# A change to a kernel

A Trainium2 kernel in raw Bass. Each change is traced through the code before it is run; then its result is given, and at the end why.

## The inputs

From the reference program:

~~~python
D_MODEL = 1024
BATCH = 1
SEQ = 512
DEPTH = 2
DEC_BATCH = 8
DEC_SEQ = 1
PAST_LEN = 512
PAGE_SIZE = 128
N_EVEN = (DEPTH + 1) // 2
N_ODD = DEPTH // 2
POOL_WIDTH = D_MODEL // 2
POOL_WINDOWS = (2, 4, 8, 16)
POOL_GROUP = POOL_WIDTH // len(POOL_WINDOWS)
POOL_BUF = max(POOL_WINDOWS) - 1
DIFF_HEADS = 4
DIFF_HALF = 64
DIFF_HEAD_DIM = 2 * DIFF_HALF
DIFF_WIDTH = DIFF_HEADS * DIFF_HEAD_DIM
Q_BLOCK = 128
EVEN_IN = POOL_WIDTH + 3 * DIFF_WIDTH
EVEN_MIX = POOL_WIDTH + DIFF_WIDTH
REL_BUCKETS = 32
REL_MAX_DIST = 128
GDN_HEADS = 8
GDN_DK = 128
GDN_DV = 128
GDN_CONV = 4
GDN_CHUNK = 64
GDN_QKV = GDN_HEADS * (2 * GDN_DK + GDN_DV)
ODD_IN = GDN_QKV + GDN_HEADS * GDN_DV + 2 * GDN_HEADS
D_FF = -(-8 * D_MODEL // (3 * 256)) * 256
EPS = 1e-6
kernel_name = 'hybrid_pool_diffattn_gdn_decode_step'
~~~

The reference program's inputs, by name, type and shape:

~~~text
x_prompt: float32 [1, 512, 1024]
x_sample: float32 [8, 1, 1024]
cache_k: float32 [40, 1, 128, 4, 128]
cache_v: float32 [40, 1, 128, 4, 128]
page_table: int32 [8, 4]
state_pool: float32 [1, 8, 15, 512]
state_conv: float32 [1, 8, 3, 3072]
state_delta: float32 [1, 8, 8, 128, 128]
norm_mix: float32 [2, 1024]
norm_ffn: float32 [2, 1024]
norm_final: float32 [1024]
rel_bias: float32 [32, 4]
w_in_even: float32 [1, 1024, 2048]
pool_w: float32 [1, 4, 128, 128]
pool_scale: float32 [1, 512]
lambda_q1: float32 [1, 64]
lambda_k1: float32 [1, 64]
lambda_q2: float32 [1, 64]
lambda_k2: float32 [1, 64]
subln_w: float32 [1, 128]
w_out_even: float32 [1, 1024, 1024]
w_in_odd: float32 [1, 1024, 4112]
conv_w: float32 [1, 4, 3072]
a_log: float32 [1, 8]
dt_bias: float32 [1, 8]
o_norm: float32 [1, 128]
w_out_odd: float32 [1, 1024, 1024]
w_gate_up: float32 [2, 1024, 5632]
w_down: float32 [2, 2816, 1024]
~~~

## The kernel

This version passes the check below. Parts that the changes do not touch are left out, as marked.

~~~python
import concourse.bass as bass
from concourse import mybir
from contextlib import ExitStack
D, SEQ, NDEC, PAST, PAGE = 1024, 512, 8, 512, 128
T = SEQ + NDEC
CH = T // 2
KD = D // 128
H0, HALF = 4, 64
PW = (2, 4, 8, 16)
DFF = 2816
KF = DFF // 128
HG = 8
# ... lines 13 to 47 left out
def hybrid_trunk(nc, xT, w_in0, w_out0, w_gu, w_dn, w_in1, w_out1, params, convw, wab, gates, cache_k, cache_v, pages,
# ... lines 49 to 52 left out
    MUL, ADD, SUB, MAX, MIN = ALU.mult, ALU.add, ALU.subtract, ALU.max, ALU.min
    ctx = ExitStack()
    with ctx:
        def sb(name, shape, dt=f32):
            return ctx.enter_context(nc.sbuf_tensor(name, shape, dt))
        def sem(name):
            return ctx.enter_context(nc.semaphore(name))
# ... lines 60 to 69 left out
        ident = sb("ident", [128, 128])
        ones = sb("ones", [128, 128])
# ... lines 72 to 74 left out
        pt = sb("pt", [1, NDEC * NPG], i32)
        ARENA = 30936
        arena = sb("arena", [128, ARENA])
        P = ctx.enter_context(nc.psum_tensor("P", [128, 8, 512], f32))
# ... lines 79 to 98 left out
        ext = a0(4 * NDEC * 16).rearrange("p (g b t) -> p g b t", g=4, b=NDEC)
        extsum = a0(4 * NDEC).rearrange("p (g b) -> p g b", g=4)
# ... lines 101 to 135 left out
        ors = [sq[:, i, 0:SEQ] for i in range(2)]
        sqd = comb
        a2 = carver()
        qkvc = a2(6 * T).rearrange("p (s a t) -> p s a t", s=2, a=3)
        sz = a2(2 * T).rearrange("p (s t) -> p s t", s=2)
        oh1 = a2(2 * T).rearrange("p (s t) -> p s t", s=2)
        mix1 = a2(KD * T)
        mh1 = mix1[:, 0:KD * T // 2].bitcast(f16).rearrange("p (a t) -> p a t", t=T)
        ml1 = mix1[:, KD * T // 2:].bitcast(f16).rearrange("p (a t) -> p a t", t=T)
        pre = a2(2 * 524).rearrange("p (s t) -> p s t", s=2)
        rs2 = a2(2 * T).rearrange("p (s t) -> p s t", s=2)
        ors1 = a2(T)
        yn1 = a2(T)
        sall = a2(HG * 128).rearrange("p (h n) -> p h n", h=HG)
        sping = a2(2 * 128).rearrange("p (s n) -> p s n", s=2)
        rest = a2(18 * 512)
        tail = a2(24 * 11).rearrange("p (a t) -> p a t", t=11)
        cext = a2(24 * NDEC * 4).rearrange("p (a b t) -> p a b t", a=24, b=NDEC)
        cw = a2(96).rearrange("p (i a) -> p i a", i=4)
        msk = a2(6 * 128).rearrange("p (m n) -> p m n", m=6)
        rows = a2(T)
        tokm = a2(4 * 40).rearrange("p (c n) -> p c n", c=4)
        selb = a2(2 * 2 * 128).rearrange("p (s m n) -> p s m n", s=2, m=2)
        gD, bD = (a2(64).rearrange("p (h b) -> p h b", h=HG) for _ in range(2))
        gate = a2(8)
        d4, kd4 = a2(4), a2(4)
        dS = a2(2 * 1024).rearrange("p (s n) -> p s n", s=2)
        um = a2(512)
# ... lines 164 to 169 stand in the diff
        ctmp = a2(24).rearrange("p (a b) -> p a b", a=3)
        (et, ets_nf_u, gamB, kbg_w, nt_z, At, dd, ddt, off1, off2, off3, d2_8, dt2_x, ya, yb, Kd, Kp, bV) = (
            rest[:, i * 512:(i + 1) * 512] for i in range(18))
        offs = (off1, off2, off3)
        rowt = rest[:, 0:4 * T].rearrange("p (s t) -> p s t", s=4)
        wabf = rest[:, 4 * T:4 * T + 320]
        wabh, wabl = (rest[:, 4 * T + 320 + 160 * i:4 * T + 480 + 160 * i].bitcast(f16).rearrange(
            "p (k n) -> p k n", k=KD) for i in range(2))
        a1 = carver()
        fh = a1(KF * T, f16).rearrange("p (a t) -> p a t", t=T)
        fl = a1(KF * T, f16).rearrange("p (a t) -> p a t", t=T)
        gt = a1(2 * T).rearrange("p (a t) -> p a t", t=T)
        ut = a1(2 * T).rearrange("p (a t) -> p a t", t=T)
        gu = a1(2 * T).rearrange("p (a t) -> p a t", t=T)
        yf = arena[:, 2 * KF * T // 2:2 * KF * T // 2 + KD * T].rearrange("p (a t) -> p a t", t=T)
        scratch = nc.dram_tensor("bias_scratch", (4, 128 * SKEW), f32).ap()
        x_in, x2_in, c_in = sem("x_in"), sem("x2_in"), sem("c_in")
        kv_in = [sem(f"kv_in{i}") for i in range(NKV)]
        w_in = [sem(f"w_in{i}") for i in range(2)]
        consts = sem("consts")
        hi_ready, lo_ready = sem("hi_ready"), sem("lo_ready")
        mm_done, pm_free = sem("mm_done"), sem("pm_free")
        z_hi, z_lo, sq_ready, ssq_ready, stat_ready = (sem("z_hi"), sem("z_lo"),
                                                                sem("sq_ready"), sem("ssq_ready"), sem("stat_ready"))
        ln_done, rstd_ready = sem("ln_done"), sem("rstd_ready")
        silu_done, prod_done, f_hi, f_lo = sem("silu_done"), sem("prod_done"), sem("f_hi"), sem("f_lo")
        outs, dve_step, pool_step, act_step = sem("outs"), sem("dve_step"), sem("pool_step"), sem("act_step")
        y_dve, h_half, sq_half, stat_half = sem("y_dve"), sem("h_half"), sem("sq_half"), sem("stat_half")
        tabB_ready, strip_ps, strip_ready, strip_out, bias_in = (sem("tabB_ready"), sem("strip_ps"),
                                                                 sem("strip_ready"), sem("strip_out"), sem("bias_in"))
        lam_pr, lam_ps, lam_ready = sem("lam_pr"), sem("lam_ps"), sem("lam_ready")
        vt_ps, vt_done = sem("vt_ps"), sem("vt_done")
        dq_ready, s_ready, s_read, nm_ready, exp_done, a_ready = (sem("dq_ready"), sem("s_ready"), sem("s_read"),
                                                                    sem("nm_ready"), sem("exp_done"), sem("a_ready"))
        at_ps, at_done, pv_done, o_evac = sem("at_ps"), sem("at_done"), sem("pv_done"), sem("o_evac")
        kv_used, dp_ready, comb_ready, ad_ps, ad_done = (sem("kv_used"), sem("dp_ready"),
                                                         sem("comb_ready"), sem("ad_ps"), sem("ad_done"))
        dec_o, ssq0_ready, qp_ready = sem("dec_o"), sem("ssq0_ready"), sem("qp_ready")
        d_ready, pool_ps, m_hi, m_lo = sem("d_ready"), sem("pool_ps"), sem("m_hi"), sem("m_lo")
        osq, ostat, oln, ors_ready, yn_ready, n_hi, n_lo = (sem("osq"), sem("ostat"), sem("oln"), sem("ors_ready"),
                                                            sem("yn_ready"), sem("n_hi"), sem("n_lo"))
        dsq, dstat, dln, drs_ready = sem("dsq"), sem("dstat"), sem("dln"), sem("drs_ready")
        dext = sem("dext")
        l1_in, l1_free, ab_split, ab_ps, ab_step, rows_ready, tok_ps, tok_done = (
            sem("l1_in"), sem("l1_free"), sem("ab_split"), sem("ab_ps"), sem("ab_step"), sem("rows_ready"),
            sem("tok_ps"), sem("tok_done"))
        conv_done, tail_done, convd_done, csilu = (sem("conv_done"), sem("tail_done"), sem("convd_done"),
                                                   sem("csilu"))
        nsq, nstat, nln, nrs, nq = sem("nsq"), sem("nstat"), sem("nln"), sem("nrs"), sem("nq")
        head_done = {e: sem(f"head_{e}") for e in HEAD_TILES}
        S = {n: head_done[e] for e, tiles in HEAD_TILES.items() for n in tiles}
        def G(name, n):
            e = next(e for e, tiles in HEAD_TILES.items() if name in tiles)
            at = [i for i, t in enumerate(HEAD_TILES[e]) if t == name]
            h, i = divmod(n - 1, len(at))
# ... lines 225 to 232 stand in the diff
        block = ctx.enter_context(nc.Block())
        def bh(i):
            return divmod(i, H0)
        def apad_slots(g):
            return bass.AP(tensor=apad[g].tensor, offset=apad[g].offset, ap=[apad[g].ap[0], [36, NDEC], [1, H0]])
        def paired(ap):
            return ap.rearrange("p (c n) -> p c n", c=2)
        @block.sync
        def _(sp):
            def weights(src, u, j, index, words):
                if not isinstance(u, int) or u >= 2:
                    sp.wait_ge(hi_ready, u - 1)
                    sp.wait_ge(lo_ready, u - 1)
                sp.dma_start(stage[:, j, 0:words], src[index].rearrange("a p n -> (a p) n")
                             if not isinstance(index, int) else src[index]).then_inc(w_in[j], 16)
            def stream(src, name, skip=0, until=None):
                base = FIRST_UNIT[name]
                n, words = [(c, w) for a, c, _, w in PHASES if a == name][0]
                with sp.Fori(skip // 2, (until or n) // 2) as i:
                    for j in range(2):
                        weights(src, base + 2 * i + j, j, bass.ds(2 * i + j, 1), words)
            def load_kv(n):
                src, b, s = (cache_k, n, n % NKV) if n < NDEC else (cache_v, n - NDEC, n % NKV)
                if n >= NKV:
                    sp.wait_ge(kv_used, n - NKV + 1)
                for g in range(NPG):
                    i = b * NPG + g
                    page = sp.value_load(pt[0:1, i:i + 1], min_val=0, max_val=cache_k.shape[0] - 1)
# ... lines 261 to 303 left out
            for n in range(11, 2 * NDEC):
# ... lines 305 to 317 left out
            for h in range(2):
                sp.dma_start(dS[:, h, :], delta_state[h]).then_inc(st_in[h], 16)
# ... lines 320 to 325 left out
            for h in range(HG):
# ... lines 327 to 331 left out
                sp.wait_ge(snew, h + 1)
                sp.dma_start(o_ds[h], dS[:, h % 2, :]).then_inc(st_out[h % 2], 16)
                if h + 2 < HG:
                    sp.wait_ge(st_out[h % 2], 16 * (h // 2 + 1))
                    sp.dma_start(dS[:, h % 2, :], delta_state[h + 2]).then_inc(st_in[h % 2], 16)
# ... lines 337 to 349 left out
            for j in range(2):
                sp.wait_ge(st_out[j], 16 * NDEC // 2)
        @block.gpsimd
        def _(pool):
            steps = [0]
            def link(ins):
                steps[0] += 1
                ins.then_inc(pool_step, 1)
                pool.wait_ge(pool_step, steps[0])
            link(nc.gpsimd.memset(ident[:, :], 0.0))
            link(nc.gpsimd.affine_select(out=ident[:, :], in_=ident[:, :], compare_op=ALU.not_equal, fill=1.0, base=0,
                                         pattern=[[-1, 128]], channel_multiplier=1))
            nc.gpsimd.memset(ones[:, :], 1.0)
# ... lines 363 to 376 left out
            link(nc.gpsimd.tensor_tensor(selg, ident[:, 0:32], ident[:, 32:64], ADD))
            for g in range(2, NPG):
                link(nc.gpsimd.tensor_tensor(selg, selg, ident[:, 32 * g:32 * g + 32], ADD))
# ... lines 380 to 402 left out
                    src = dst
                if i >= 1:
                    pool.wait_ge(pool_ps, i)
                link(nc.gpsimd.tensor_scalar(dT[:, 0:SEQ], src[:, 16:], 1.0 / w, None, MUL))
                link(nc.gpsimd.tensor_tensor(dT[:, 0:w - 1], src[:, 16:15 + w], inv[:, 0:w - 1], MUL))
                link(nc.gpsimd.tensor_tensor(dT[:, 0:SEQ], dT[:, 0:SEQ], upad[:, g, 16:16 + SEQ], SUB))
                pool.wait_ge(dext, i + 1)
                link(nc.gpsimd.tensor_scalar(dT[:, SEQ:T], extsum[:, g, :], 1.0 / w, None, MUL))
                nc.gpsimd.tensor_tensor(dT[:, SEQ:T], dT[:, SEQ:T], ext[:, g, :, 15], SUB).then_inc(d_ready, 1)
            sum_squares(1)
            def ffn_up(layer):
                name = f"gu{layer}"
                def body(i):
                    t = FIRST_TILE[name] + 4 * i
                    f = 2 * (11 * layer + i)
                    for j in range(2):
                        pool.wait_ge(silu_done, f + j + 1)
                        pool.wait_ge(pm_free, t + 2 + j + 1)
                        nc.gpsimd.tensor_tensor(gu[:, j, :], gt[:, j, :], ut[:, j, :], MUL).then_inc(prod_done, 1)
                    for j in range(2):
                        pool.wait_ge(f_hi, f + j + 1)
                        nc.gpsimd.tensor_tensor(fl[:, bass.ds(2 * i + j, 1), :], gu[:, j:j + 1, :],
                                                fh[:, bass.ds(2 * i + j, 1), :], SUB).then_inc(f_lo, 1)
                    pool.wait_ge(f_lo, f + 2)
                with pool.Fori(0, 11) as i:
                    body(i)
            ffn_up(0)
            sum_squares(2)
# ... lines 431 to 436 stand in the diff
            pool.wait_ge(l1_in, 16 * 5)
            def tail_of(h, kind):
                pool.wait_ge(pm_free, FIRST_TILE["in1"] + 4 * h + kind + 1)
                nc.gpsimd.tensor_copy(tail[:, 8 * kind + h, :], pre[:, (3 * h + kind) % 2, SEQ:SEQ + 11]
                                      ).then_inc(tail_done, 1)
            def decode_conv(h, kinds):
                n = len(kinds)
                pool.wait_ge(tail_done, 3 * h + kinds[-1] + 1)
                a = slice(8 * kinds[0] + h, 8 * kinds[-1] + h + 1, 8)
                link(nc.gpsimd.tensor_copy(cext[:, a, :, 3], tail[:, a, 3:11]))
                dst = qkvc[:, h % 2, kinds[0]:kinds[-1] + 1, SEQ:]
                for i in range(4):
                    wt = cw[:, i, a].unsqueeze(2).to_broadcast([128, n, NDEC])
                    link(nc.gpsimd.tensor_tensor(dst if i == 0 else ctmp[:, 0:n, :], cext[:, a, :, i], wt, MUL))
                    if i > 0:
                        link(nc.gpsimd.tensor_tensor(dst, dst, ctmp[:, 0:n, :], ADD))
                pool.nop().then_inc(convd_done, 1)
            def square(h, kind):
                pool.wait_ge(csilu, 3 * h + kind + 1)
                if h >= 1:
                    pool.wait_ge(nstat, 2 * h)
                x = qkvc[:, h % 2, kind, :]
                nc.gpsimd.tensor_tensor(sq[:, kind, :], x, x, MUL).then_inc(nsq, 1)
            def normalize(h, kind):
                pool.wait_ge(nrs, 2 * h + kind + 1)
                x = qkvc[:, h % 2, kind, :]
                nc.gpsimd.tensor_tensor(x, x, rs2[:, kind, :], MUL).then_inc(nq, 1)
            def select_head(h):
                if h >= 2:
                    pool.wait_ge(*G("gb_ps", h - 1))
                nc.gpsimd.tensor_copy(selb[0:40, h % 2, 0, :], ident[0:40, h:h + 1].to_broadcast([40, 128]))
                nc.gpsimd.tensor_copy(selb[0:40, h % 2, 1, :], ident[0:40, 32 + h:33 + h].to_broadcast([40, 128])
                                      ).then_inc(S["selb"], 1)
            def gate_out(h):
                pool.wait_ge(yo, h + 1)
                pool.wait_ge(zsilu, h + 1)
                nc.gpsimd.tensor_tensor(yn1, yn1, sz[:, h % 2, :], MUL).then_inc(yz, 1)
            def gate_lo(h):
                pool.wait_ge(m1_hi, h + 1)
                nc.gpsimd.tensor_tensor(ml1[:, h, :], yn1, mh1[:, h, :], SUB).then_inc(m1_lo, 1)
            def two(ap):
                return ap.rearrange("p (t x) -> p t x", t=2)
            tail_of(0, 0)
            tail_of(0, 1)
            decode_conv(0, (0, 1))
            square(0, 0)
            square(0, 1)
            tail_of(0, 2)
            decode_conv(0, (2,))
            select_head(0)
            normalize(0, 0)
            normalize(0, 1)
            def four(ap):
                return ap.rearrange("p (c n) -> p c n", c=4)
            def mask(i):
                return msk[:, i, :].unsqueeze(1).to_broadcast([128, 4, 128])
            for h in range(HG):
                p, n = h + 1, h - 1
                q, k = qkvc[:, h % 2, 0, :], qkvc[:, h % 2, 1, :]
                pool.wait_ge(nq, 2 * h + 2)
# ... lines 497 to 502 stand in the diff
                pool.wait_ge(*G("ets", h + 1))
                nc.gpsimd.tensor_tensor(four(et), four(et), mask(0), MUL).then_inc(S["eti"], 1)
                pool.wait_ge(*G("gam", h + 1))
                pool.wait_ge(*G("kk_ps", h + 1))
                nc.gpsimd.tensor_tensor(kbg_w, kbg_w, gamB, MUL).then_inc(S["kbg"], 1)
                pool.wait_ge(*G("nf", h + 1))
                for l in range(3):
                    nc.gpsimd.tensor_tensor(four(offs[l]), four(ets_nf_u), mask(3 + l), MUL).then_inc(S["om"], 1)
                if n >= 0:
                    gate_out(n)
                pool.wait_ge(*G("qk_ps", h + 1))
                nc.gpsimd.tensor_tensor(q[:, 0:SEQ], q[:, 0:SEQ], gamB, MUL).then_inc(S["qd"], 1)
                if n >= 0:
                    gate_lo(n)
                if p < HG:
                    tail_of(p, 0)
                    tail_of(p, 1)
                pool.wait_ge(kqs_ps, h + 1)
                pool.wait_ge(*G("gd", h + 1))
                v = dS[:, h % 2, :].rearrange("p (b n) -> p b n", b=NDEC)
                nc.gpsimd.tensor_tensor(v, v, gD[:, h, :].unsqueeze(2).to_broadcast([128, NDEC, 128]), MUL
                                        ).then_inc(sdec, 1)
                if p < HG:
                    decode_conv(p, (0, 1))
                    select_head(p)
                    tail_of(p, 2)
                    square(p, 0)
                    square(p, 1)
# ... lines 531 to 539 left out
        def _(act):
            def split_hi(u, j, words):
                act.wait_ge(w_in[j], 16)
                nc.scalar.activation(wh[:, j, 0:words], stage[:, j, 0:words], ACT.Copy, scale=WS).then_inc(hi_ready, 1)
            def next_split(name, i, j):
# ... lines 545 to 550 left out
                nc.scalar.activation(wh[:, j, 0:words], stage[:, j, 0:words], ACT.Copy, scale=WS).then_inc(hi_ready, 1)
# ... lines 552 to 555 left out
            def norm_tile(b, k, name):
                act.wait_ge(pm_free, FIRST_TILE[name] + k + 1)
                if b < 4:
                    nc.scalar.activation(zh[:, k, :], hT[:, k, :], ACT.Copy,
                                         scale=par[:, NORM[b] + k:NORM[b] + k + 1]).then_inc(z_hi, 1)
                else:
                    nc.scalar.activation(yf[:, k, :], hT[:, k, :], ACT.Copy, scale=par[:, P_FIN + k:P_FIN + k + 1]
# ... lines 563 to 574 left out
            def split_in(u):
                act.wait_ge(w_in[u % 2], 16 * (u // 2 + 1))
                act.wait_ge(mm_done, 2 * u - 2)
                nc.scalar.activation(wh[:, u % 2, 0:WORDS[u]], stage[:, u % 2, 0:WORDS[u]], ACT.Copy, scale=WS
                                     ).then_inc(hi_ready, 1)
            for half in range(2):
                act.wait_ge(*((x_in, 32) if half == 0 else (x2_in, 16)))
                for k in range(4 * half, 4 * half + 4):
                    nc.scalar.activation(zh[:, k, :], hT[:, k, :], ACT.Copy, scale=par[:, NORM[0] + k:NORM[0] + k + 1]
# ... lines 584 to 592 left out
            def strip(h):
                act.wait_ge(strip_ps, h + 1)
                nc.scalar.activation(strips[:, h, :].rearrange("p (c n) -> p c n", c=2),
                                     P[:, 6:8, 0:NB // 2] if h % 2 == 0 else P[:, 4:6, 0:NB // 2], ACT.Copy
# ... lines 597 to 612 left out
            def value_tokens(pair, bank):
                for c in range(2):
                    act.wait_ge(vt_ps, 2 * pair + c + 1)
                    nc.scalar.activation(vtok[:, 2 * c:2 * c + 2, 256 * pair:256 * pair + 256], paired(P[:, bank + c, :]),
                                         ACT.Copy).then_inc(vt_done, 1)
            def head_out(h):
                act.wait_ge(pv_done, 4 * h + 4)
                nc.scalar.activation(oT[:, h, 0:SEQ], P[:, 7, :], ACT.Copy).then_inc(o_evac, 1)
# ... lines 621 to 630 left out
            def mix_hi(h):
                act.wait_ge(yn_ready, h + 1)
                act.wait_ge(kv_used, NDEC)
                nc.scalar.activation(mh[:, 4 + h, 0:SEQ], oT[:, h, 0:SEQ], ACT.Copy).then_inc(n_hi, 1)
            def pool_hi(i):
                act.wait_ge(pool_ps, i + 1)
                nc.scalar.activation(paired(mh[:, GROUPS[i], :]), P[:, 0:2, 0:CH], ACT.Copy,
# ... lines 638 to 648 left out
            for s in range(16):
                h, qt = divmod(s, 4)
# ... lines 651 to 659 left out
                if s == 14:
                    act.wait_ge(kv_used, 2 * NDEC)
                    nc.scalar.activation(td[:, 0:512], P[:, 2, :], ACT.Copy).then_inc(ad_done, 1)
# ... lines 663 to 665 left out
                nc.scalar.activation(aT[:, 0:w], P[:, 6, 0:w], ACT.Copy).then_inc(at_done, 1)
# ... lines 667 to 676 left out
                if s == 9:
                    act.wait_ge(ad_ps, 1)
                    act.wait_ge(consts, 2)
                    nc.scalar.activation(aD, P[:, 3, 128:160], ACT.Copy)
                    for g in range(NPG):
                        ins = nc.scalar.activation(
                            apad_slots(g), P[:, 3, 32 * g:32 * g + 32].rearrange("p (b h) -> p b h", b=NDEC), ACT.Copy)
# ... lines 684 to 693 left out
            nc.scalar.activation(mh[:, 4:8, SEQ:], oT[:, :, SEQ:], ACT.Copy).then_inc(n_hi, 1)
            head_factor(3)
            act.wait_ge(yn_ready, 5)
            nc.scalar.activation(mh[:, 7, 0:SEQ], oT[:, 3, 0:SEQ], ACT.Copy).then_inc(n_hi, 1)
# ... lines 698 to 704 left out
            def ffn_up(layer):
                name = f"gu{layer}"
                act.preload_act_table(ACT.Silu)
                def body(i):
# ... lines 709 to 714 left out
                    for j in range(2):
                        act.wait_ge(prod_done, f + j + 1)
                        nc.scalar.activation(fh[:, bass.ds(2 * i + j, 1), :], gu[:, j:j + 1, :], ACT.Copy
# ... lines 718 to 727 left out
            nc.scalar.activation(wabh.rearrange("p k n -> p (k n)"), wabf, ACT.Copy, scale=WS).then_inc(ab_split, 1)
# ... lines 729 to 733 left out
            nc.scalar.activation(rowt[0:8, 1, :], rowt[0:8, 1, :], ACT.Ln, bias=ones[0:8, 0:1]).then_inc(ab_step, 1)
# ... lines 735 to 743 left out
            def silu_qk(h):
                act.wait_ge(convd_done, 2 * h + 1)
                for kind in range(2):
                    act.wait_ge(conv_done, 12 * h + 4 * kind + 4)
                    x = qkvc[:, h % 2, kind, :]
                    nc.scalar.activation(x, x, ACT.Silu).then_inc(csilu, 1)
            def silu_vz(h):
                act.wait_ge(pm_free, FIRST_TILE["in1"] + 4 * h + 4)
                nc.scalar.activation(sz[:, h % 2, :], sz[:, h % 2, :], ACT.Silu).then_inc(zsilu, 1)
                act.wait_ge(convd_done, 2 * h + 2)
                act.wait_ge(conv_done, 12 * h + 12)
                nc.scalar.activation(qkvc[:, h % 2, 2, :], qkvc[:, h % 2, 2, :], ACT.Silu).then_inc(csilu, 1)
            def head_square(h):
                act.wait_ge(*G("o", h + 1))
                act.wait_ge(du, h + 1)
# ... lines 759 to 768 left out
            def head_hi(h):
                act.wait_ge(yz, h + 1)
                nc.scalar.activation(mh1[:, h, :], yn1, ACT.Copy).then_inc(m1_hi, 1)
# ... lines 772 to 778 left out
            nc.scalar.activation(tokm, P[:, 6, 0:160].rearrange("p (c n) -> p c n", c=4), ACT.Copy
                                 ).then_inc(tok_done, 1)
            def evac(dst, bank, ready, name, h):
                act.wait_ge(*G(ready, h + 1))
                nc.scalar.activation(dst, P[:, bank, :], ACT.Copy).then_inc(S[name], 1)
            for h in range(HG):
                p, n = h + 1, h - 1
                act.wait_ge(*G("gb_ps", h + 1))
                nc.scalar.activation(gamB, P[:, 2, :], ACT.Exp).then_inc(S["gam"], 1)
                nc.scalar.activation(gD[:, h, :], P[:, 7, 0:8], ACT.Exp).then_inc(S["gd"], 1)
                if n >= 0:
                    head_factor(n)
                act.wait_ge(*G("ex", h + 1))
                nc.scalar.activation(et, et, ACT.Exp).then_inc(S["et"], 1)
                nc.scalar.activation(kd4, d4, ACT.Exp).then_inc(S["kd4"], 1)
                act.preload_act_table(ACT.Silu)
                next_split("in1", h, 1)
                silu_vz(h)
                act.wait_ge(*G("d", h + 1))
                evac(ets_nf_u, 6, "n_ps", "nf", h)
                act.wait_ge(*G("tk_ps", h + 1))
                act.wait_ge(*G("kd4", h + 1))
                for c in range(4):
                    ins = nc.scalar.activation(Kd[:, c * 128:(c + 1) * 128], P[:, 7, c * 128:(c + 1) * 128], ACT.Copy,
                                               scale=kd4[:, c:c + 1])
                ins.then_inc(S["kd"], 1)
                evac(d2_8, 2, "d2_ps", "d2", h)
                evac(dd, 6, "d4_ps", "d4", h)
                act.wait_ge(*G("y1", h + 1))
                evac(ddt, 7, "dt4_ps", "dt4", h)
                act.wait_ge(*G("tv_ps", h + 1))
                for c in range(4):
                    ins = nc.scalar.activation(bV[:, c * 128:(c + 1) * 128], P[:, 5, c * 128:(c + 1) * 128], ACT.Copy,
                                               scale=tokm[:, c, 32 + h:33 + h])
                ins.then_inc(S["bv"], 1)
# ... lines 814 to 819 stand in the diff
                    if l == 0:
# ... lines 821 to 830 stand in the diff
                if p < HG:
                    silu_qk(p)
                act.preload_act_table_set("natural_log_exp_and_others")
                if p < HG:
                    norm_l2(p, 0)
                act.wait_ge(*G("o_ps", h + 1))
                if h >= 2:
                    act.wait_ge(yo, h - 1)
                nc.scalar.activation(oh1[:, h % 2, 0:SEQ], P[:, 7, :], ACT.Copy).then_inc(S["o"], 1)
                if p < HG:
                    norm_l2(p, 1)
                head_square(h)
            head_factor(HG - 1)
            head_hi(HG - 1)
            project_out("out1", 3)
            ffn_up(1)
            name = "dn1"
            for i in range(4):
                for j in range(2):
                    if 2 * i + j < KD - 1:
                        norm_tile(4, 2 * i + j, name)
                    next_split(name, i, j)
            act.wait_ge(ssq_ready, 3 * KD + 6)
            for c in range(2):
                act.wait_ge(h_half, c + 1)
                nc.scalar.activation(sq[:, 1, c * CH:(c + 1) * CH], hT[:, KD - 1, c * CH:(c + 1) * CH], ACT.Square
                                     ).then_inc(sq_half, 1)
            nc.scalar.activation(yf[:, KD - 1, :], hT[:, KD - 1, :], ACT.Copy, scale=par[:, P_FIN + KD - 1:P_FIN + KD]
                                 ).then_inc(z_hi, 1)
# ... lines 860 to 866 left out
        def _(dve):
            steps = [0]
            def link(ins):
                steps[0] += 1
                ins.then_inc(dve_step, 1)
                dve.wait_ge(dve_step, steps[0])
# ... lines 873 to 929 left out
            def maximum(s):
                h, qt = divmod(s, 4)
# ... lines 932 to 967 left out
            def decode_maximum():
                dve.wait_ge(kv_used, NDEC)
# ... lines 970 to 973 left out
            def decode_weights():
# ... lines 975 to 979 left out
                nc.vector.tensor_scalar(pnew, ones[:, :], td[:, PAST:PAST + 1], None, MUL)
# ... lines 981 to 993 left out
            def decode_out():
                dve.wait_ge(ad_done, 1)
                link(nc.vector.tensor_tensor(vn.rearrange("p (b h) -> p b h", b=NDEC),
                                             aD.rearrange("p (b h) -> p b h", b=NDEC),
# ... lines 998 to 1113 left out
            def convolve(h, kind, i):
                a, e = 8 * kind + h, 3 * h + kind
                x, c = pre[:, e % 2, :], qkvc[:, h % 2, kind, 0:SEQ]
# ... lines 1117 to 1132 left out
            for c in range(4):
                nc.vector.tensor_tensor_scan(rows[0:8, c * 128:(c + 1) * 128], ones[0:8, :],
                                             rowt[0:8, 2, c * 128:(c + 1) * 128], 0.0, MUL, ADD)
            nc.vector.tensor_copy(rows[0:8, SEQ:], rowt[0:8, 2, SEQ:])
            leave(0, 3)
            link(nc.vector.tensor_scalar(rowt[32:40, 1, :], rowt[32:40, 1, :], 1.0, None, ADD))
            nc.vector.reciprocal(rows[32:40, :], rowt[32:40, 1, :]).then_inc(rows_ready, 1)
            next_split("in1", 0, 0)
            def split_quarter(u, j, c):
                q = slice(c * UQ, (c + 1) * UQ)
                dve.wait_ge(hi_ready, u + 1)
                ins = nc.vector.scalar_tensor_tensor(out=wl[:, j, q], in0=stage[:, j, q], scalar=WS,
                                                     in1=wh[:, j, q], op0=MUL, op1=SUB)
                if c == 3:
                    ins.then_inc(lo_ready, 1)
            def four(ap):
                return ap.rearrange("p (c n) -> p c n", c=4)
            def mask(i):
                return msk[:, i, :].unsqueeze(1).to_broadcast([128, 4, 128])
            def add(dst, bank, src, ready, name, count, op=ADD):
                dve.wait_ge(*G(ready, count))
                if op == ADD:
                    nc.vector.tensor_tensor(dst, P[:, bank, :], src, ADD).then_inc(S[name], 1)
                else:
                    nc.vector.tensor_tensor(dst, src, P[:, bank, :], SUB).then_inc(S[name], 1)
            def head_scale(h):
                dve.wait_ge(o1rs, h + 1)
                if h >= 1:
                    dve.wait_ge(m1_lo, h)
                nc.vector.scalar_tensor_tensor(out=yn1, in0=oh1[:, h % 2, :], scalar=par[:, P_ONORM:P_ONORM + 1],
                                               in1=ors1, op0=MUL, op1=MUL).then_inc(yo, 1)
# ... lines 1164 to 1179 stand in the diff
                nc.vector.tensor_tensor(um[0:36, :].rearrange("p (b n) -> p b n", b=4),
                                        urow[0:36, :].unsqueeze(1).to_broadcast([36, 4, 128]),
                                        pick[0:36, :].unsqueeze(2).to_broadcast([36, 4, 128]), MUL
                                        ).then_inc(um_s, 1)
            def decode_state(h):
                dve.wait_ge(outer_ps, h + 1)
                dve.wait_ge(sdec, h + 1)
                v = dS[:, h % 2, :].rearrange("p (c n) -> p c n", c=2)
                nc.vector.tensor_tensor(v, P[:, 2:4, :], v, ADD).then_inc(snew, 1)
            dve.wait_ge(tok_done, 1)
            for h in range(HG):
                p, n = h + 1, h - 1
                k = qkvc[:, h % 2, 1, 0:SEQ]
                dve.wait_ge(*G("gd", h + 1))
                for c in range(4):
                    nc.vector.tensor_scalar(et[:, c * 128:(c + 1) * 128], P[:, 2, c * 128:(c + 1) * 128],
                                            tokm[:, c, h:h + 1], 0.0, SUB, MIN)
                nc.vector.tensor_tensor(d4, P[:, 2, :].rearrange("p (c n) -> p c n", c=4)[:, :, 127],
                                        tokm[:, :, h], SUB).then_inc(S["ex"], 1)
                nc.vector.tensor_copy(bD[:, h, :], P[:, 7, 8:16]).then_inc(S["bd"], 1)
                dve.wait_ge(nq, 2 * h + 2)
                nc.vector.tensor_tensor(kbg_w, P[:, 3, :], k, MUL).then_inc(S["kb"], 1)
                for i in range(4):
                    convolve(h, 2, i)
                dve.wait_ge(*G("ets", h + 1))
                dve.wait_ge(*G("kk_ps", h + 1))
                nc.vector.tensor_tensor(nt_z, P[:, 4, :], ets_nf_u, MUL).then_inc(S["nt"], 1)
                dve.wait_ge(*G("nt", h + 1))
                nc.vector.tensor_tensor(four(ddt), four(nt_z), mask(2), MUL).then_inc(S["dt"], 1)
# ... lines 1209 to 1218 left out
                nc.vector.scalar_tensor_tensor(out=four(ya), in0=four(ddt), scalar=-1.0,
                                               in1=ident[:, :].unsqueeze(1).to_broadcast([128, 4, 128]),
# ... lines 1221 to 1308 left out
        def _(pe):
# ... lines 1310 to 1382 left out
            def last_strips():
# ... lines 1384 to 1387 left out
                nc.tensor.matmul(P[:, 6, 0:2], ones[0:64, :], lpr[0:64, :], start=True, stop=True).then_inc(lam_ps, 1)
            def scores(s):
                h, qt = divmod(s, 4)
# ... lines 1391 to 1411 left out
            def value_tokens(pair, bank):
                for c in range(4):
                    for h in range(2):
                        mm = nc.tensor.transpose(P[:, bank + c // 2, 256 * (c % 2) + 128 * h:256 * (c % 2) + 128 * h + 128],
                                                 qkv[:, 8 + 2 * pair + h, c * 128:(c + 1) * 128], ident[:, :])
                    if c % 2:
                        mm.then_inc(vt_ps, 1)
            def fill_in(t, ks):
                u, n = divmod(t, 2)
# ... lines 1421 to 1430 left out
            def decode_scores(b):
                if b == 0:
                    pe.wait_ge(qp_ready, 1)
                if b == NDEC - 1:
# ... lines 1435 to 1438 left out
                    nc.tensor.matmul(P[:, 3, 0:1], qk2, ones[:, 0:1], start=False, stop=True)
                pe.wait_ge(kv_in[b % NKV], 16 * NPG * (b // NKV + 1))
                for h in range(H0):
                    mm = nc.tensor.matmul(P[32 * h:32 * h + 32, 2, :], qpad[:, 256 * h + 32 * b:256 * h + 32 * b + 32],
                                          kv[:, b % NKV, :, h * 128:(h + 1) * 128], start=False, stop=(b == NDEC - 1))
# ... lines 1444 to 1451 left out
            def decode_values(b):
                n = NDEC + b
# ... lines 1454 to 1456 left out
                for g in range(NPG):
                    mm = nc.tensor.matmul(P[32 * g:32 * g + 32, 2, :], apad[g][:, b * 32:b * 32 + 32],
                                          kv[:, n % NKV, g, :], start=(b == 0), stop=(b == NDEC - 1))
# ... lines 1460 to 1476 left out
            def turn_weights(s):
# ... lines 1478 to 1480 left out
                for c in range(s % 4 + 1):
                    mm = nc.tensor.transpose(P[:, 6, c * 128:(c + 1) * 128], am[:, c * 128:(c + 1) * 128], ident[:, :])
                mm.then_inc(at_ps, 1)
            def attend(s):
                h, qt = divmod(s, 4)
# ... lines 1486 to 1600 left out
            def stat_l2(h, kind):
# ... lines 1602 to 1604 left out
                for c in range(2):
                    mm = nc.tensor.matmul(stat[:, c, :], ones[:, :], sq[:, kind, c * CH:(c + 1) * CH],
# ... lines 1607 to 1614 left out
            def project_part(h, part):
                kind, k = divmod(part, KD)
# ... lines 1617 to 1633 left out
            def turn(bank, src, name):
                for c in range(4):
                    cc = slice(c * 128, (c + 1) * 128)
                    mm = nc.tensor.transpose(P[:, bank, cc], src[:, cc], ident[:, :])
# ... lines 1638 to 1644 left out
            for c in range(4):
                mm = nc.tensor.transpose(P[:, 6, 40 * c:40 * c + 40], rows[0:40, c * 128:(c + 1) * 128],
                                         ident[0:40, 0:40])
# ... lines 1648 to 1657 left out
            for h in range(HG):
                q, k, v = (qkvc[:, h % 2, i, 0:SEQ] for i in range(3))
# ... lines 1660 to 1690 left out
                turn(7, k, "tk_ps")
                fill(3)
                ready(h, "nt")
                turn(6, nt_z, "n_ps")
                fill(2)
                ready(h, "kbg")
                turn(4, kbg_w, "tkb_ps")
                fill(1)
                ready(h, "d", "dt", "gam")
                chunks(2, ddt, dd, "d2_ps")
                chunks(3, dd, ddt, "dt2_ps")
                fill(3)
                ready(h, "d2", "dt2", "nf", "kd")
                chunks(6, dt2_x, d2_8, "d4_ps")
                chunks(7, d2_8, dt2_x, "dt4_ps")
                ready(h, "y1")
                chunks(2, d2_8, ya, "y2_ps")
                ready(h, "at")
                pe.wait_ge(csilu, 3 * h + 3)
                turn(5, v, "tv_ps")
                fill(3)
                ready(h, "d4", "dt4", "y2", "kp")
                chunks(3, ddt, dd, "d8_ps")
                chunks(4, dd, yb, "y3_ps")
                fill(2)
                ready(h, "d8", "y3")
                chunks(6, d2_8, ya, "y4_ps")
                fill(3)
# ... lines 1719 to 1728 stand in the diff
                    pe.wait_ge(*G("xt", 4 * h + l + 1))
                    turn(5, src, "x_ps")
# ... lines 1731 to 1736 stand in the diff
                            mm = nc.tensor.matmul(P[:, 2 + c, :], krow[32 * c:32 * c + 4, :],
                                                  um[32 * c:32 * c + 4, :], start=True, stop=True)
                        mm.then_inc(outer_ps, 1)
                    pe.wait_ge(*G("x", 3 * h + l + 1))
                    pe.wait_ge(*G("z", 3 * h + l + 1))
                    chunks(6, dt2_x, nt_z, "v_ps")
                    fill(1)
# ... lines 1744 to 1750 stand in the diff
                chunks(5, ya, bV, "u_ps")
                fill(1)
                pe.wait_ge(snew, h + 1)
                for c in range(4):
                    cc = slice(c * 128, (c + 1) * 128)
                    s_prev = sping[:, (c - 1) % 2, :]
                    if c == 1:
                        ready(h, "w", "qd")
                    if c > 0:
                        pe.wait_ge(*G("s", 4 * h + c))
                        nc.tensor.matmul(P[:, 2, cc], kbg_w[:, cc], s_prev, start=True, stop=True
                                         ).then_inc(S["ws_ps"], 1)
                        nc.tensor.matmul(P[:, 7, cc], s_prev, q[:, cc], start=True, stop=False)
                    if c == 1:
                        fill(1)
                    elif c > 1 and h + 1 < HG:
                        stat_l2(h + 1, c - 2)
                    pe.wait_ge(*G("u", 4 * h + c + 1))
                    nc.tensor.matmul(P[:, 3, cc], Kd[:, cc], ets_nf_u[:, cc], start=True, stop=True
                                     ).then_inc(S["ds_ps"], 1)
                    mm = nc.tensor.matmul(P[:, 7, cc], ets_nf_u[:, cc], At[:, cc], start=(c == 0), stop=True)
                    if c == 0:
                        fill(1)
                mm.then_inc(S["o_ps"], 1)
                fill(4)
            def out1_mid():
                pe.wait_ge(*G("s", 4 * HG))
                stat_head(HG - 1)
# ... lines 1779 to 1796 left out
def kernel(**inputs):
# ... lines 1798 to 1832 left out
    arrays = {
# ... lines 1834 to 1847 left out
        "pool_state": np.pad(a["state_pool"][0].reshape(NDEC, 15, 4, 128).transpose(3, 2, 0, 1),
                             ((0, 0), (0, 0), (0, 0), (0, 1))),
        "conv_state": np.pad(a["state_conv"][0].reshape(NDEC, 3, 24, 128).transpose(3, 2, 0, 1),
                             ((0, 0), (0, 0), (0, 0), (0, 1))),
        "delta_state": np.ascontiguousarray(a["state_delta"][0].transpose(1, 2, 0, 3)).reshape(HG, 128, NDEC * 128),
# ... lines 1853 to 1860 left out
    outs = {"o_y": (128, KD, T), "o_k": (128, 4, T), "o_v": (128, 4, T), "o_pp": (128, 4, 15),
            "o_ps": (128, 4, NDEC, 16), "o_ct": (128, 24, 11), "o_cs": (128, 24, NDEC, 4),
            "o_dp": (128, HG, 128), "o_ds": (HG, 128, NDEC * 128)}
# ... lines 1864 to 1870 left out
    return (feat["o_y"][None, :SEQ], feat["o_y"][SEQ:, None], k[None, None, :SEQ], v[None, None, :SEQ],
            k[SEQ:, None, None], v[SEQ:, None, None],
            r["o_pp"].transpose(2, 1, 0).reshape(1, 1, 15, 512),
            r["o_ps"][:, :, :, 1:].transpose(2, 3, 1, 0).reshape(1, NDEC, 15, 512),
            r["o_ct"][:, :, :3].transpose(2, 1, 0).reshape(1, 1, 3, 3072),
            r["o_cs"][:, :, :, 1:].transpose(2, 3, 1, 0).reshape(1, NDEC, 3, 3072),
            r["o_dp"].transpose(1, 0, 2)[None, None],
            r["o_ds"].reshape(HG, 128, NDEC, 128).transpose(2, 0, 1, 3)[None])
~~~

## The check

Each version is built for the chip and then run in the instruction-level simulator with its race detector on. The run must end, and the outputs must be finite and agree with the reference within bounds. A version can fail by a data race, a semaphore race, a deadlock, NaN or inf, wrong values, a read of memory that it has not written, or a refusal by the build. The simulator fills memory that was never written with NaN and refuses most reads of bytes that still belong to an earlier tile.

## Change 1, to the kernel above

~~~diff
--- before.py
+++ after.py
@@ -164,6 +164,7 @@
         krow, urow = a2(128), a2(128)
         kpad, upadd = a2(64), a2(64)
         od, t8, qkp = a2(8), a2(8), a2(8)
+        qkpad, kqr = a2(256), a2(256)
         ud = upadd.rearrange("p (t x) -> p t x", t=2)[:, :, 0:4]
         kd2 = kpad.rearrange("p (t x) -> p t x", t=2)[:, :, 0:4]
         pick = a2(4)
@@ -225,8 +226,8 @@
             return head_done[e], len(HEAD_TILES[e]) * h + at[i] + 1
         st_in = [sem(f"st_in{i}") for i in range(2)]
         st_out = [sem(f"st_out{i}") for i in range(2)]
-        dprep, kqs_ps, du, du_ps, krow_s, urow_s, um_s, outer_ps, sdec, snew, zsilu = (
-            sem("dprep"), sem("kqs_ps"), sem("du"), sem("du_ps"), sem("krow_s"),
+        dprep, kqt_ps, kqr_s, kqs_ps, du, du_ps, krow_s, urow_s, um_s, outer_ps, sdec, snew, zsilu = (
+            sem("dprep"), sem("kqt_ps"), sem("kqr_s"), sem("kqs_ps"), sem("du"), sem("du_ps"), sem("krow_s"),
             sem("urow_s"), sem("um_s"), sem("outer_ps"), sem("sdec"), sem("snew"), sem("zsilu"))
         o1sq, o1stat, o1ln, o1rs, yo, yz, m1_hi, m1_lo = (sem("o1sq"), sem("o1stat"), sem("o1ln"), sem("o1rs"),
                                                           sem("yo"), sem("yz"), sem("m1_hi"), sem("m1_lo"))
@@ -431,6 +432,7 @@
             pool.wait_ge(pm_free, FIRST_TILE["in1"])
             nc.gpsimd.memset(rows[0:40, :], 0.0)
             nc.gpsimd.memset(kpad, 0.0)
+            nc.gpsimd.memset(qkpad, 0.0)
             nc.gpsimd.memset(upadd, 0.0)
             link(nc.gpsimd.tensor_tensor(pick[0:36, :], ident[0:36, 0:4], ident[0:36, 32:36], ADD))
             nc.gpsimd.memset(pre[:, :, 0:3], 0.0).then_inc(l1_free, 1)
@@ -497,6 +499,8 @@
                 if h >= 1:
                     pool.wait_ge(kqs_ps, h)
                 nc.gpsimd.tensor_copy(kd2, two(k[:, SEQ:]))
+                nc.gpsimd.tensor_copy(qkpad.rearrange("p (b x) -> p b x", b=NDEC)[:, :, 0:2],
+                                      qkvc[:, h % 2, 0:2, SEQ:].rearrange("p m b -> p b m"))
                 nc.gpsimd.tensor_tensor(qkp, q[:, SEQ:], k[:, SEQ:], MUL).then_inc(dprep, 1)
                 pool.wait_ge(*G("et", h + 1))
                 nc.gpsimd.tensor_tensor(four(ets_nf_u), four(et), mask(1), MUL).then_inc(S["ets"], 1)
@@ -814,6 +818,8 @@
                 evac(d2_8, 3, "d8_ps", "d8", h)
                 if n >= 0:
                     head_hi(n)
+                act.wait_ge(kqs_ps, h + 1)
+                nc.scalar.activation(kqr, P[:, 4, 0:256], ACT.Copy).then_inc(kqr_s, 1)
                 for l in range(3):
                     act.wait_ge(*G("x_ps", 3 * h + l + 1))
                     nc.scalar.activation(dt2_x, P[:, 5, :], ACT.Copy).then_inc(S["x"], 1)
@@ -821,10 +827,10 @@
                         act.wait_ge(kqs_ps, h + 1)
                         if h >= 1:
                             act.wait_ge(outer_ps, h)
-                        nc.scalar.activation(krow[0:36, :], P[0:36, 4, 32:160], ACT.Copy).then_inc(krow_s, 1)
+                        nc.scalar.activation(krow[0:36, :], P[0:36, 4, 264:392], ACT.Copy).then_inc(krow_s, 1)
                     if l == 1:
                         act.wait_ge(du_ps, h + 1)
-                        nc.scalar.activation(urow[0:36, :], P[0:36, 4, 160:288], ACT.Copy).then_inc(urow_s, 1)
+                        nc.scalar.activation(urow[0:36, :], P[0:36, 4, 264:392], ACT.Copy).then_inc(urow_s, 1)
                 if p < HG:
                     next_split("in1", p, 0)
                 evac(kbg_w, 4, "w_ps", "w", h)
@@ -1164,16 +1170,16 @@
             def two(ap):
                 return ap.rearrange("p (t x) -> p t x", t=2)
             def decode_update(h):
-                dve.wait_ge(kqs_ps, h + 1)
+                dve.wait_ge(kqt_ps, h + 1)
                 dve.wait_ge(krow_s, h + 1)
                 dve.wait_ge(csilu, 3 * h + 3)
-                kqS = P[:, 4, 0:16].rearrange("p (b m) -> p b m", m=2)
+                kqS = P[:, 4, 0:256].rearrange("p (b x) -> p b x", b=NDEC)
                 g = gD[:, h, :]
                 nc.vector.tensor_tensor(od, kqS[:, :, 0], g, MUL)
                 link(nc.vector.tensor_tensor(t8, kqS[:, :, 1], g, MUL))
                 link(nc.vector.tensor_tensor(t8, qkvc[:, h % 2, 2, SEQ:], t8, SUB))
                 link(nc.vector.tensor_tensor(ud, two(t8), two(bD[:, h, :]), MUL))
-                link(nc.vector.tensor_tensor(two(t8), ud, two(P[:, 4, 16:24]), MUL))
+                link(nc.vector.tensor_tensor(two(t8), ud, two(P[:, 4, 256:264]), MUL))
                 nc.vector.tensor_tensor(oh1[:, h % 2, SEQ:], od, t8, ADD).then_inc(du, 1)
             def decode_rows(h):
                 dve.wait_ge(urow_s, h + 1)
@@ -1719,10 +1725,11 @@
                 pe.wait_ge(st_in[h % 2], 16 * (h // 2 + 1))
                 pe.wait_ge(dprep, h + 1)
                 for b in range(NDEC):
-                    nc.tensor.matmul(P[:, 4, 2 * b:2 * b + 2], dS[:, h % 2, b * 128:(b + 1) * 128],
-                                     qkvc[:, h % 2, 0:2, SEQ + b], start=True, stop=True)
-                nc.tensor.matmul(P[:, 4, 16:24], ones[:, :], qkp, start=True, stop=True)
-                nc.tensor.transpose(P[0:36, 4, 32:160], kpad[:, 0:36], ident[:, :]).then_inc(kqs_ps, 1)
+                    i, t = divmod(b, 4)
+                    nc.tensor.matmul(P[32 * t:32 * t + 32, 4, 128 * i:128 * i + 128], qkpad[:, 32 * b:32 * b + 32],
+                                     dS[:, h % 2, b * 128:(b + 1) * 128], start=True, stop=True)
+                nc.tensor.matmul(P[:, 4, 256:264], ones[:, :], qkp, start=True, stop=True)
+                nc.tensor.transpose(P[0:36, 4, 264:392], kpad[:, 0:36], ident[:, :]).then_inc(kqs_ps, 1)
                 ready(h, "bv")
                 for l in range(3):
                     src = yb if l % 2 == 0 else ya
@@ -1731,6 +1738,12 @@
                     pe.wait_ge(*G("om", 3 * h + l + 1))
                     chunks(7, offs[l], src, "z_ps")
                     fill(1)
+                    if l == 0:
+                        pe.wait_ge(kqr_s, h + 1)
+                        for i in range(2):
+                            mm = nc.tensor.transpose(P[:, 4, 128 * i:128 * i + 128], kqr[:, 128 * i:128 * i + 128],
+                                                     ident[:, :])
+                        mm.then_inc(kqt_ps, 1)
                     if l == 2:
                         pe.wait_ge(um_s, h + 1)
                         for c in range(2):
@@ -1744,7 +1757,7 @@
                     if l == 1:
                         pe.wait_ge(du, h + 1)
                         pe.wait_ge(krow_s, h + 1)
-                        nc.tensor.transpose(P[0:36, 4, 160:288], upadd[:, 0:36], ident[:, :]).then_inc(du_ps, 1)
+                        nc.tensor.transpose(P[0:36, 4, 264:392], upadd[:, 0:36], ident[:, :]).then_inc(du_ps, 1)
                 pe.wait_ge(*G("xt", 4 * h + 4))
                 pe.wait_ge(urow_s, h + 1)
                 chunks(4, Kp, ya, "w_ps")
~~~

### Trace

1. Hunks in the diff's order.
   - Arena: `qkpad, kqr = a2(256), a2(256)`, placed before `pick` and `ctmp`.
   - Semaphores: `kqt_ps` and `kqr_s` are new.
   - Pool setup: `memset(qkpad, 0.0)`.
   - Pool head: a copy of q and k decode columns into `qkpad`, before the `dprep` increment.
   - ACT: `kqr` copied from `P[:, 4, 0:256]` before the l loop; `krow` and `urow` now read `P[0:36, 4, 264:392]`.
   - DVE `decode_update`: waits `kqt_ps`, reads bank 4 columns 0:256 and 256:264.
   - PE: eight matmuls with 32 output partitions, shifted qkp and kpad outputs, two transposes at l == 0, and a shifted `upadd` transpose.

2. Does the arena hold 512 more words? With T = 520, the running totals are: `qkvc` 3120, `sz` 4160, `oh1` 5200, `mix1` 9360, `pre` 10408, `rs2` 11448, `ors1` and `yn1` 12488, `sall` 13512, `sping` 13768, `rest` 22984, `tail` 23248, `cext` 24016, `cw` 24112, `msk` 24880, `rows` 25400, `tokm` 25560, `selb` 26072, `gD`/`bD` 26200, `gate`, `d4` and `kd4` 26216, `dS` 28264, `um` 28776, `krow`/`urow` 29032, pads 29160, the three 8s 29184, `qkpad`/`kqr` 29696, `pick` 29700, `ctmp` 29724. `ARENA = 30936`, so 1212 words, 4848 bytes, remain. The FFN carve ends at 11440 + 4160 = 15600 with `yf`, below `qkpad` at 29184.

3. Are the `qkpad` bytes defined and correctly laid out? The memset zeroes all 256 columns. The view `(b x)` has x = 32, and `[:, :, 0:2]` is [128, 8, 2]; the source becomes [128, 8, 2] with q at 0 and k at 1. It follows `pool.wait_ge(nq, 2 * h + 2)`. Both are SBUF operands with partitions in dim 0. For h = 1 the copy follows `pool.wait_ge(kqs_ps, h)`, that is kqs_ps >= 1, posted by the last PE instruction of head 0's group. The older readers have finished. `dprep` is posted by the following Pool instruction; each core serves its own partitions in order, and completion is joined over all eight, so PE sees the copy.

4. Matmul shapes and values. For b = 0, i = 0, t = 0: lhsT is [128, 32], rhs [128, 128], output partitions 0:32, columns 0:128. For b = 5, i = 1, t = 1: partitions 32:64, columns 128:256. For b = 7: partitions 96:128, columns 128:256. All 128 partitions by 256 columns are written. Each `start=True` clears bits, not data, and each group is a single matmul, so no partial sum is lost. `ones` times `qkp` lands at 256:264 and the kpad transpose at 264:392, disjoint and inside 512 words.

5. Does transposing back give the indices DVE uses? Source `kqr` row 32t + x, columns 128i + n, becomes partition n, column 128i + 32t + x = 32b + x. `kqS` with x = 32 takes 0 for qS and 1 for kS. The arithmetic in `decode_update` is unchanged. Values hold.

6. Is bank 4 free when the eight matmuls begin? The earlier writer is `chunks(4, dd, yb, "y3_ps")`, and `ready(h, "d8", "y3")` comes before `y4_ps`, hence before this group. The named y3 consumer has therefore read it.

7. Could a cycle arise? ACT waits `kqs_ps` before l = 0; PE posts it before `ready(h, "bv")`, after `st_in` and `dprep`. PE at l = 0 waits `kqr_s`, which ACT posts before waiting on `x_ps`. DVE waits `kqt_ps`; PE reaches it after `xt` 4h+1, `om` and `fill(1)`. The DVE call site and `fill` are left out. The old `decode_update` already waited for `krow_s`, which follows `x_ps` and so needs `xt` 4h+1. Printed lines show no cycle.

8. Who touches bank 4 during l = 0? ACT's order is: `kqr` copy, posting `kqr_s`; wait `x_ps` 3h+1; `dt2_x` copy, posting `x`; then `krow[0:36, :]` from `P[0:36, 4, 264:392]`, posting `krow_s`. PE's order is: `turn(5, src, "x_ps")`, `chunks(7, ...)` for z, `fill(1)`, `pe.wait_ge(kqr_s, h + 1)`, then two transposes writing `P[:, 4, 0:256]`. The question is whether anything puts the `krow` read before those writes.

9. Take h = 0. `kqr_s` reaches 1 before ACT even waits for `x_ps`, so it says nothing of `krow`. PE's wait for `x` at 1 stands after the transposes, and `x` is posted before the `krow` read anyway. `pe.wait_ge(krow_s, h + 1)` appears only at l == 1. Could a left-out wait inside `fill(1)` supply it? After the `krow` copy ACT next needs `x_ps` 2, which PE posts only in l = 1, so ACT's sole later signal available is `krow_s`. DVE consumes that in `decode_update` only after `kqt_ps`, which these very transposes post. No printed path through ACT or DVE orders the two.

10. Is the reverse order forced, transposes before the read? ACT waits for `x_ps` 1, posted before the transposes, and `outer_ps` h, from the previous head. Neither covers them. So the read and the writes are unordered both ways.

11. Do disjoint columns help? The Trainium skill's PSUM page says that a TensorE write and a ScalarE read on one bank and one 32-partition quadrant at the same time collide even at different columns, giving an error and wrong reads. The transposes write all four quadrants; `krow` reads quadrants 0 and 1. The columns 0:256 and 264:392 therefore give no protection. This repeats for each head.

12. Remaining accesses. DVE's read of bank 4 waits for both `kqt_ps` and `krow_s`, so it is clear of ACT. The `upadd` transpose waits `du` and `krow_s`, so overwriting 264:392 is safe; `urow` waits `du_ps`, and `w_ps` waits `urow_s`. `kqr` is rewritten in head h+1 after ACT passed `du_ps` h+1, which follows head h's transposes in PE order. The `kqr` read itself is held from PE's next bank 4 write by `kqr_s`.

13. Weighing: sizes, layout, initialization and index algebra hold. The fault is the missing order between PE's two `kqt_ps` transposes and ACT's `krow` read in bank 4, quadrants 0 and 1, first met in head 0. It is unordered in the program, and the times are close: one ACT copy precedes the read while z chunks and a fill precede the writes. The forecast is a PSUM bank conflict reported as a data race.

Verdict before the run: it fails with a data race (chance of passing: 8 in 100).

### Result

The version failed with a data race.

~~~text
PsumBankConflict: PSUM bank conflict (core 0): PE WRITE(P) and the earlier Activation READ(P) both use PSUM bank 4, partitions 0-31, and nothing orders them: the earlier instruction is Activation instruction #270 and engine PE is only synchronized with Activation instructions through #268.
Prior Instruction I-2797 : ACT Activation wait:S[kqs_ps]>=1 out=[dt.float32@arena_set+28776:[[30936, 36], [1, 128]]] in=[dt.float32@P_set+2312:[[4096, 36], [1, 128]], 0, 1, 0] func=ActivationFunctionType.Copy  update:S[krow_s]++1
Current Instruction I-8633 :  PE Matmult wait:S[kqr_s]>=1 out=[dt.float32@P_set+2048:[[4096, 128], [1, 128]]] in=[dt.float32@ident_set:[[128, 128], [1, 128]], dt.float32@arena_set+29440:[[30936, 128], [1, 128]]] start_tensor_calc=True stop_tensor_calc=True is_transpose=True tile_size=(128, 128) tile_position=(0, 0) 
~~~

## Trying a fix

Steps 8 to 11 found this: I-2797, Activation #270, is the `krow` read at 2048 + 264 in bank 4; I-8633 is the first `kqt_ps` transpose. `kqr_s` orders PE only through #268. A `krow_s` wait there covers both transposes.

~~~diff
--- before.py
+++ after.py
@@ -1741,4 +1741,5 @@
                     if l == 0:
                         pe.wait_ge(kqr_s, h + 1)
+                        pe.wait_ge(krow_s, h + 1)
                         for i in range(2):
                             mm = nc.tensor.transpose(P[:, 4, 128 * i:128 * i + 128], kqr[:, 128 * i:128 * i + 128],
~~~

PE now starts both transposes after the `krow` read has completed. The risk is a deadlock, but `krow` needs only `x_ps` 3h+1 and `kqs_ps` h+1, both posted earlier by PE, and `outer_ps` h from the previous head; PE also waited for the preceding `x` soon afterwards. Bank 4 then passes to DVE through `kqt_ps` and back through `du`. A second fault in left-out lines remains possible but unlikely. Chance of passing: 91 in 100.

The patched version passed the check.

The run confirms that the added `krow_s` wait removes the conflict and brings no deadlock; the patched version was not run on a chip. The patch cures the fault and keeps the whole change. It gives up the overlap of the `krow` read with the two transposes, which the bank rule forbids. Since `krow` follows the `dt2_x` copy on ACT, the transposes now also come after that copy. The later `krow_s` wait at l == 1 is now redundant and harmless. No other printed place needs mending.

## Why change 1 failed

The deciding rule goes by bank and 32-partition quadrant, not by column; the PSUM page of the Trainium skill states it. In the passing kernel the first printed PE write to bank 4 after `kqs_ps` was the `upadd` transpose, behind `pe.wait_ge(krow_s, h + 1)`.

On a chip. Accesses that overlap raise `PSUM_COLLISION` and mostly give wrong reads, says the skill; whether these overlap in time there is not run.

The trace in hindsight. The forecast was right. Steps 8 and 9 decided it, and step 11 added that disjoint columns do not protect; these steps hold.

The sum in step 2 agrees with the message, which places `krow` at arena offset 28776 and `kqr` at 29440.

Step 7 rested on the left-out DVE call site and `fill`. The patched version ran to the end with every wait of the failing version in its place and one more, so those waits form no cycle. Step 6 rested on left-out `ready` and y3 consumer lines; the patched version, unchanged there, showed no conflict. The layout algebra of steps 4 and 5 is supported by the patched version, which keeps those matmuls and transposes and gives outputs within bounds.

To carry over. When a change adds a PE write to a PSUM bank that another engine also reads or writes, find that engine's accesses in the quadrants that both touch, whatever the columns. Check that each is ordered before or after the PE write, by a wait on a semaphore posted by the earlier of the two, by a later compute instruction of the same engine, or by an instruction ordered after its completion, directly or through other engines. A semaphore posted by an earlier copy on the same engine does not cover a later read.
